# A change to a kernel

A Trainium2 kernel in raw Bass. Each change is traced through the code before it is run; then its result is given, and at the end why.

## The inputs

From the reference program:

~~~python
D_MODEL = 1024
BATCH = 1
SEQ = 512
DEPTH = 1
GRID_W = 64
CTX_LEN = 256
N_MIXERS = 2
N_CONV_LAYERS = (DEPTH + N_MIXERS - 1) // N_MIXERS
N_DELTA_LAYERS = DEPTH // N_MIXERS
CONV_WIDTH = 31
DN_HEADS = 8
DN_HEAD_DIM = D_MODEL // DN_HEADS
DN_SHORT_CONV = 5
DN_CHUNK = 64
N_DIRS = 2
DN_QKV = 3 * D_MODEL
DN_IN = 4 * D_MODEL + 2 * N_DIRS * DN_HEADS
FFN_HIDDEN = 4 * D_MODEL
EPS = 1e-6
DEPTH_2 = 2
N_DIFF_HEADS = 6
DIFF_HEAD_DIM = 64
DIFF_V_DIM = 2 * DIFF_HEAD_DIM
N_FOURIER_GROUPS = 4
FOURIER_GROUP_DIM = 64
ATTN_QK_W = N_DIFF_HEADS * 2 * DIFF_HEAD_DIM
ATTN_V_W = N_DIFF_HEADS * DIFF_V_DIM
FOURIER_W = N_FOURIER_GROUPS * FOURIER_GROUP_DIM
EVEN_IN_W = 2 * ATTN_QK_W + ATTN_V_W + FOURIER_W
EVEN_MIX_W = ATTN_V_W + FOURIER_W
CONV_K = 3
N_EXPERTS = 16
EC_CAPACITY_FACTOR = 2
D_EXPERT = 1024
ROPE_BASE = 10000.0
Q_BLOCK = 128
N_EVEN = (DEPTH_2 + 1) // 2
N_ODD = DEPTH_2 // 2
_drawn_inputs = setup_inputs
def setup_inputs(seed=0):
    out = dict(first_inputs(seed))
    for name, value in second_inputs(seed + 1).items():
        if name != "x":
            out[name + "_2"] = value
    return out
def setup_inputs(seed=0):
    import zlib
    import numpy as np
    out = dict(_drawn_inputs(seed))
    spreads = {}
    factors = {'norm1_g': 8.0,
     'norm2_g': 4.751,
     'conv_b_pw1': 8.0,
     'conv_b_dw': 6.403,
     'conv_ln_g': 8.0,
     'conv_ln_b': 8.0,
     'conv_b_pw2': 6.919,
     'norm_mix_2': 4.344,
     'norm_ffn_2': 5.709,
     'attn_q_norm_2': 8.0,
     'attn_k_norm_2': 8.0,
     'lam_q2_2': 3.125,
     'lam_k2_2': 2.686,
     'attn_subln_2': 8.0}
    for name, (base, spread) in spreads.items():
        noise = np.random.default_rng([zlib.crc32(name.encode()), seed]).standard_normal(out[name].shape)
        drawn = base * np.exp(spread * noise) if base else spread * noise
        out[name] = __import__('jax').numpy.asarray(drawn.astype(out[name].dtype))
    for name, factor in factors.items():
        out[name] = (out[name] * factor).astype(out[name].dtype)
    return out
~~~

## The kernel

This version passes the check below. Parts that the changes do not touch are left out, as marked.

~~~python
from contextlib import ExitStack
import numpy as np
import concourse.bass as bass
from concourse import mybir
F32 = mybir.dt.float32
ALU = mybir.AluOpType
ACT = mybir.ActivationFunctionType
AX = mybir.AxisListType
P = 128
D = 1024
DT = D // P
N = 512
NT = N // P
# ... lines 14 to 16 left out
SEGS = 8
SEG = 64
TAPS = 31
# ... lines 20 to 25 left out
HD = 64
# ... lines 27 to 30 left out
H = N // 2
# ... lines 32 to 39 left out
MOD_SUMS = {3: (3, 1), 4: (3, 2), 5: (4, 1), 6: (5, 1), 7: (6, 1), 8: (7, 1), 9: (8, 1)}
# ... lines 41 to 51 left out
COL = {}
# ... lines 53 to 60 left out
    COL[_n] = _at
    _at += _w
VEC_ROWS = [128, 123, 48 + 2 * TAPS, 128, 128, TAPS]
KCOL = {}
# ... lines 65 to 69 left out
KW = _at
K_FIRST = KCOL["upto"][0]
# ... lines 72 to 85 left out
    row, col = np.arange(N) // 64, np.arange(N) % 64
# ... lines 87 to 101 left out
def block_kernel(nc, A, out):
    def blk(w, r0, c0):
        return w[r0:r0 + D, c0:c0 + N].rearrange("(k p) n -> p k n", p=P)
    mods = [A["w_mod"][0], A["ada_w_2"][0], A["ada_w_2"][1]]
# ... lines 106 to 112 left out
    def add(src, release, slot=None):
        n = len(stream)
        stream.append((src, n % RING if slot is None else slot))
        owner_release.append(release)
# ... lines 117 to 127 stand in the diff
        if j == 0:
            T_TAPS = tiles(["dve"])
        if j % 2:
            T_CV[j - 1] = tiles(["act"])
    T_CV[DT - 1] = tiles(["act"])
    pw1_rows = A["conv_w_pw1"][0].rearrange("(k p) n -> p k n", p=P)
# ... lines 134 to 139 stand in the diff
    B_PW2 = [add(blk(A["conv_w_pw2"][0], 0, b * N), ("tile_done", T_PW2 + 4 * b + 4)) for b in range(2)]
    T_W1, T_W2 = {}, {}
# ... lines 142 to 145 left out
    for kind, i in MLP_LOADS:
# ... lines 147 to 153 left out
                release = ("tile_done", T_W2[half] + 4 * nh + 3) if kq else ("w2_half", 2 * half + nh + 1)
            B_W[i] = add(src, release, 2 + i % 2)
        else:
            rnd, q = 3 + i // 4, i % 4
            B_MOD.setdefault(rnd, []).append(add(blk(mods[rnd // 3], 0, (rnd % 3) * 2048 + q * N), ("mod_part", i + 1),
                                                 4 + i % 2))
    T_C = tiles(["act"] * 4)
# ... lines 161 to 180 left out
    FIRST = len(stream)
# ... lines 182 to 184 left out
    T_H, T_AFF, T_POS, T_LG = {}, {}, {}, {}
# ... lines 186 to 192 left out
    for part, half in UNITS:
# ... lines 194 to 201 left out
    SECOND = len(stream)
# ... lines 203 to 223 left out
    with ExitStack() as ctx:
        def sb(name, shape, dt=F32):
            return ctx.enter_context(nc.sbuf_tensor(name, shape, dt))
        S = {}
# ... lines 228 to 230 left out
        psum = ctx.enter_context(nc.psum_tensor("psum", [P, 8, 512], F32))
        STAT, MISC = 6, 7
        SCATTER = (6, 7, 4)
        ring = sb("ring", [P, RING * BLK])
        xT = sb("xT", [P, DT, N])
        hT = sb("hT", [P, DT, N])
        arena = sb("arena", [P, 12288])
        K = sb("K", [P, KW])
        vecT = sb("vecT", [P, 5 * P + TAPS])
        cpad = sb("cpad", [P, DT, 32])
        mod_rows = sb("mod_rows", [P, N])
        mod_raw = sb("mod_raw", [P, 9, 2, 16])
        modv = sb("modv", [P, 4, 48])
        gain = sb("gain", [P, 8, DT])
        gain1 = sb("gain1", [P, DT])
        sq = sb("sq", [P, 2, N])
        rms = sb("rms", [P, N])
        rstd = sb("rstd", [P, N])
# ... lines 249 to 254 stand in the diff
        gqk = sb("gqk", [P, 3])
        g_row = sb("g_row", [P, 2, HD])
        qk_ms = sb("qk_ms", [P, 15, 8])
# ... lines 258 to 269 left out
        ident, upto = const("ident"), const("upto")
# ... lines 271 to 282 left out
        def carve(base, at, *shape):
            n = int(np.prod(shape))
            v = base[:, at:at + n]
            if len(shape) == 2:
                v = v.rearrange("p (a b) -> p a b", a=shape[0])
            if len(shape) == 3:
                v = v.rearrange("p (a b c) -> p a b c", a=shape[0], b=shape[1])
            return v
# ... lines 291 to 298 left out
        x_tok = hT[:, :, :].rearrange("p a b -> p (a b)").rearrange("p (t d) -> p t d", t=NT)
# ... lines 300 to 315 left out
        x_ms, x_rms, x_inv = (carve(ntok, 16 + 8 * m, 2, NT) for m in range(3))
# ... lines 317 to 368 left out
        out_tok = carve(arena, 0, NT, D)
        def quarters(half):
            return half.rearrange("s (k p) -> s p k", k=4)
# ... lines 372 to 378 stand in the diff
            "sq_ready", "sq_used", "rms_ready", "scaled", "h_ready",
# ... lines 380 to 393 left out
        FREE = {"act": S["act_free"], "dve": S["dve_free"]}
        def emptied(t0):
            return lambda j: (FREE[tile_free[t0 + j][0]], tile_free[t0 + j][1])
# ... lines 397 to 435 left out
        def arrived(eng, n):
# ... lines 437 to 444 stand in the diff
        HALF_ORDER = [(j, half) for js, half in ((0, 0), (0, 1), (4, 1), (4, 0)) for j in range(js, js + 4)]
        SUMMED = {NORM2: DT - 1, FFN0: DT - 1, MIX1: 5, FFN1: 4}
        ROUTED = (FFN0, FFN1)
        ROUTE_GAIN = (4, 6)
        ROUTE_MOD = (1, 3)
# ... lines 450 to 453 left out
        def _(sp):
# ... lines 455 to 507 left out
                sp.wait_ge(S["tile_done"], (T_U[len(UNITS) - 1] if layer else T_WO + 4) + 4)
# ... lines 509 to 548 left out
            def load_small():
                for m, name in enumerate(("lam_q1_2", "lam_k1_2", "lam_q2_2", "lam_k2_2")):
                    sp.dma_start(lam_in[:, m, :], A[name][0].partition_broadcast(P)).then_inc(S["small_in"], 16)
                for m, name in enumerate(("attn_q_norm_2", "attn_k_norm_2")):
                    sp.dma_start(g_row[:, m, :], A[name][0].partition_broadcast(P)).then_inc(S["small_in"], 16)
                for layer in range(2):
# ... lines 555 to 561 stand in the diff
                    sp.dma_start(K[:, K_FIRST:K_LAST], A["const_k"][:, K_FIRST:K_LAST]).then_inc(S["const_rest"], 16)
                    load_taps()
                if n == 12:
                    load_small()
                if n == B_IN[1]:
                    sp.wait_ge(S["mlp_part"], 22 + 12 + 5 + 3)
                    sp.dma_start(ctx_tok[:, :, :], A["ctx_2"][0].rearrange("(t p) d -> p t d", p=P))\
                        .then_inc(S["ctx_in"], 16)
# ... lines 570 to 583 left out
        def _(pool):
            link_n = [0]
            def link(ins):
                link_n[0] += 1
                ins.then_inc(S["pool_link"], 1)
                pool.wait_ge(S["pool_link"], link_n[0])
            pool.memset(cpad[:, :, :], 0.0).then_inc(S["pads_zero"], 1)
            pool.memset(eps[:, :], EPS).then_inc(S["pads_zero"], 1)
            pool.memset(one[:, :], 1.0).then_inc(S["pads_zero"], 1)
            pool.memset(eps_v[:, :], EPS * P).then_inc(S["pads_zero"], 1)
            pool.memset(arena[:, 0:2 * UREP], 0.0).then_inc(S["pads_zero"], 1)
# ... lines 595 to 600 stand in the diff
                    ins = pool.tensor_tensor(modv[:, v, 16 * r:16 * r + 16], mod_raw[:, rnd, m, :], bias, ALU.add)
                    if v == slots[-1]:
                        ins.then_inc(S["mod_ready"], 1)
                    else:
                        link(ins)
                pool.wait_ge(S["mod_ready"], rnd + 1)
            def sum_squares(n, heads=False):
                for j in range(1, SUMMED[n]):
                    g = DT * n + j - (DT - SUMMED[MIX1] if n > MIX1 else 0)
                    pool.wait_ge(S["sq_ready"], g + 1)
                    if j == 1:
                        pool.wait_ge(S["scaled"], DT * SCALES[n])
# ... lines 613 to 615 left out
                            pool.wait_ge(S["o_ready"], HEADS)
                        pool.tensor_tensor(rms[:, :], sq[:, 0, :], sq[:, 1, :], ALU.add).then_inc(S["sq_used"], 2)
# ... lines 618 to 624 stand in the diff
                link(pool.tensor_scalar(gain1[:, :], modv[:, v, part:part + 8], 1.0, None, ALU.add))
                made.append(len(made) + 1)
# ... lines 627 to 633 stand in the diff
            pool.tensor_tensor(feature_w[:, :, 1], final_g, final_g, ALU.mult).then_inc(S["feature_w"], 1)
            pool.wait_ge(S["feature_w"], 2)
# ... lines 636 to 638 left out
            pool.wait_ge(S["const_rest"], 16)
            for m, j in enumerate(PE_CONV):
                if m >= 2:
# ... lines 642 to 648 stand in the diff
            mod_bias(2)
            made.append(len(made) + 1)
            pool.tensor_tensor(gain[:, 7, :], modv[:, 0, 16:24], vecT[:, COL["b_pw2"]:COL["b_pw2"] + 8], ALU.mult)\
                .then_inc(S["gains"], 1)
# ... lines 653 to 660 left out
                    pool.tensor_tensor(gain[:, 2, :], gain[:, 2, :], final_g, ALU.mult).then_inc(S["gains"], 1)
# ... lines 662 to 693 left out
            for m in range(2):
                pool.tensor_tensor(rope_cos[m], wave_cos, g_row[:, m, :].unsqueeze(1).to_broadcast([P, NT, HD]), ALU.mult)\
                    .then_inc(S["rope_tab"], 1)
                own, sin, g = (x.rearrange("p t (a b c) -> p t a b c", a=2, b=2) for x in
# ... lines 698 to 701 left out
            for layer in range(2):
                sum_squares(ROUTED[layer], layer == 0)
                if layer == 0:
# ... lines 705 to 710 stand in the diff
                rows(act, vec_rows[at:at + w, 0, :], A[name][0].rearrange("(r p) -> r p", p=P))
            for name, at in (("c_ctx_2", 16), ("final_g", 40)):
                rows(act, vec_rows[at:at + 8, 0, :], A[name].rearrange("(r p) -> r p", p=P))
# ... lines 714 to 723 left out
            def link(ins):
                link_n[0] += 1
                ins.then_inc(S["act_link"], 1)
                act.wait_ge(S["act_link"], link_n[0])
            def squares(n, src, ready, width=N, js=range(DT), order=None):
                for j in js:
                    g = DT * n + (j if order is None else order) - (DT - SUMMED[MIX1] if n > MIX1 else 0)
                    act.wait_ge(*ready(j))
                    if g >= 2:
                        act.wait_ge(S["sq_used"], g - 1)
# ... lines 734 to 741 stand in the diff
                for j in range(SUMMED[MIX1], DT):
                    act.wait_ge(*ready(j))
                    act.activation(late_sq[j - SUMMED[MIX1]], xT[:, j, :], ACT.Square).then_inc(S["late_sq"], 1)
            def token_root(n):
                if n == NORM2:
                    act.wait_ge(S["sq_used"], DT * NORM2 + DT)
                else:
                    act.wait_ge(S["n_ms"], 1)
                act.activation(n_tok[:, 0, :], psum[:, STAT, 0:NT], ACT.Sqrt, bias=eps[:, 0:1])\
                    .then_inc(S["rms_ready"], 1)
# ... lines 752 to 756 left out
            def shift(n, dst, bias, func=ACT.Identity):
                for j in range(DT):
                    act.wait_ge(S["scaled"], DT * SCALES[n] + j + 1)
                    act.activation(dst[:, j, :], dst[:, j, :], func, bias=bias[:, j:j + 1]).then_inc(S["h_ready"], 1)
            def mod_row(s):
                act.wait_ge(S["mod_row"], s + 1)
                act.activation(mod_rows[:, :], psum[:, MISC, :], ACT.Copy, scale=1.0 if s < 3 else float(P))\
                    .then_inc(S["mod_row_sb"], 1)
            def mod_turned(s):
                act.wait_ge(S["mod_turned"], s + 1)
                rnd, cond = MOD_SUMS.get(s, (s, 1))
                view = psum[:, MISC, :].rearrange("p (j q c) -> p q j c", j=4, q=4)
                act.activation(mod_raw[:, rnd, cond - 1, :].rearrange("p (q j) -> p q j", q=4), view[:, :, :, 0], ACT.Copy)\
# ... lines 770 to 784 stand in the diff
                    act.wait_ge(S["tile_done"], t + 1)
                    if j - 2 in PE_CONV:
                        act.wait_ge(S["u_ready"], PE_CONV.index(j - 2) + 1)
# ... lines 788 to 795 stand in the diff
                for r in (2, 3):
# ... lines 797 to 800 left out
            def conv_out(j):
                t = T_CV[j]
                act.wait_ge(S["tile_done"], t + 1)
                act.activation(cv[:, j, :], psum[:, t % 6, :], ACT.Identity,
                               bias=vecT[:, COL["b_dw"] + j:COL["b_dw"] + j + 1]).then_inc(FREE["act"], 1)
            for m in range(4):
# ... lines 807 to 812 stand in the diff
            mod_row(1)
# ... lines 814 to 817 left out
            act.activation(tmp[:, 0, :], psum[:, STAT, :], ACT.Copy).then_inc(S["mean_sb"], 1)
# ... lines 819 to 824 left out
            for j in range(DT):
                t = T_PW2 + j
                act.wait_ge(S["tile_done"], t + 1)
                if j >= 2:
                    act.wait_ge(S["x_pw2"], j - 1)
                act.activation(tmp[:, j % 2, :], psum[:, t % 6, :], ACT.Identity, bias=gain[:, 7, j:j + 1],
                               scale=modv[:, 0, 16 + j:17 + j]).then_inc(FREE["act"], 1)
# ... lines 832 to 865 left out
                    act.wait_ge(S["tile_done"], t + 2)
# ... lines 867 to 897 left out
            act.wait_ge(S["tile_done"], T_W1[1] + 16)
# ... lines 899 to 921 left out
                act.wait_ge(S["tile_done"], T_C + m + 1)
# ... lines 923 to 936 left out
                act.wait_ge(S["tile_done"], t + 1)
# ... lines 938 to 993 left out
                act.wait_ge(S["tile_done"], T_IC[3] + t + 1)
# ... lines 995 to 998 left out
            act.wait_ge(S["tile_done"], T_IU[3] + 2)
# ... lines 1000 to 1005 left out
                        act.wait_ge(S["tile_done"], T_F1 + 3)
# ... lines 1007 to 1009 left out
                    act.wait_ge(S["tile_done"], t + 1)
# ... lines 1011 to 1077 left out
                    act.wait_ge(S["tile_done"], t + 1)
# ... lines 1079 to 1137 left out
                    act.wait_ge(S["tile_done"], t + 2)
# ... lines 1139 to 1151 left out
        def _(pe):
# ... lines 1153 to 1157 left out
            def dense(t, w, col, src, kts, width=N, start=True, stop=True, ready=None):
                bank = psum[:, t % 6, :]
                for k in range(kts):
                    if ready is not None:
                        pe.wait_ge(*(ready(k) if callable(ready) else (S[ready[0]], ready[1] + k + 1)))
                    ins = pe.matmul(bank[:, 0:width], w[:, k, col:col + P], src(k), start=start and k == 0,
                                    stop=stop and k == kts - 1)
                return ins
# ... lines 1166 to 1172 left out
                ins.then_inc(S["tile_done"], 1)
            def norm_stat(n, width=N, js=range(DT)):
                for j in js:
                    if n and j == 0:
                        pe.wait_ge(S["rms_ready"], n)
                    g = DT * n + j
                    pe.wait_ge(S["sq_ready"], g + 1)
                    ins = pe.matmul(psum[:, STAT, 0:width], const("ones_d"), sq[:, g % 2, 0:width], start=j == 0,
                                    stop=j == DT - 1)
                    ins.then_inc(S["sq_used"], 1)
# ... lines 1183 to 1252 left out
                    ins.then_inc(S["tile_done"], 1)
            def x_stat(src, tile, tts, w, last=False):
                for m, tt in enumerate(tts):
# ... lines 1256 to 1259 left out
                    else:
                        ins = pe.matmul(at, src[:, P * m:P * m + P], feature_w[:, tile, :], start=False, stop=last,
                                        skip_group_check=True)
                return ins
            def x_widen(which):
                bank = (MISC, STAT)[which]
# ... lines 1266 to 1269 left out
            def router_shift(layer):
                pe.wait_ge(S["mod_ready"], 9)
                pe.wait_ge(S["small_in"], 16 * 8)
                for k in range(DT):
                    col = modv[:, ROUTE_MOD[layer], 24 + k:25 + k].to_broadcast([P, P])
# ... lines 1275 to 1280 left out
                for q in range(4):
                    for k in range(4):
                        ins = pe.matmul(psum[32 * q:32 * q + 32, MISC, 2 * E + 8 * k:2 * E + 8 * k + 8],
                                        ident.rearrange("p (m k) -> p k m", k=4)[:, k, :], affine[:, :, :, q],
# ... lines 1285 to 1294 stand in the diff
                    for q in range(4):
                        ins = pe.matmul(psum[32 * q:32 * q + 32, MISC, :], cpad[:, k, :], w[:, k % 2, q * N:(q + 1) * N],
                                        start=k == 0, stop=k == DT - 1, skip_group_check=True)
                ins.then_inc(S["mod_row"], 1)
            def mod_sum(s):
                rnd, cond = MOD_SUMS[s]
                pe.wait_ge(S["mod_raw_ready"], s)
                pe.wait_ge(S["mod_part"], 4 * (rnd - 2))
# ... lines 1303 to 1305 left out
                ins.then_inc(S["mod_row"], 1)
            def mod_turn(rnd):
                pe.wait_ge(S["mod_row_sb"], rnd + 1)
                for j in range(4):
                    ins = pe.transpose(psum[:, MISC, j * P:(j + 1) * P], mod_rows[:, j * P:(j + 1) * P], ident)
                ins.then_inc(S["mod_turned"], 1)
# ... lines 1312 to 1332 stand in the diff
                bank = begin(t).rearrange("p (s w) -> p s w", s=SEGS)
# ... lines 1334 to 1336 left out
                for g in range(ROUNDS):
                    for c in range(SHIFTS):
                        ins = pe.matmul(bank[32 * c:32 * c + 32, :, :], taps[m % 2][:, g, c, :],
                                        u[:, c, :, SHIFTS * g:SHIFTS * g + SEG], start=g == 0, stop=g == ROUNDS - 1,
                                        skip_group_check=True)
                ins.then_inc(S["tile_done"], 1)
            def conv_mean(j):
# ... lines 1344 to 1347 left out
                return pe.matmul(psum[:, STAT, :], const("ones_d"), cv[:, j, :], start=j == 0, stop=j == DT - 1)
# ... lines 1349 to 1362 stand in the diff
                if m:
# ... lines 1364 to 1372 left out
            for j in range(DT):
# ... lines 1374 to 1378 left out
                dense(t, w, (j % 4) * P, lambda k: hT[:, k, :], DT,
                      ready=("h_ready", 8) if j == 0 else None).then_inc(S["tile_done"], 1)
# ... lines 1381 to 1413 left out
                product(t, s2, t2[0], True).then_inc(S["tile_done"], 1)
# ... lines 1415 to 1422 left out
                product(t + 1, w_quarter(slot, 1, 0), hT[:, 4:8, 0:H]).then_inc(S["tile_done"], 1)
# ... lines 1424 to 1427 left out
                product(t + 2, w_quarter(slot, 1, 1), t4[0]).then_inc(S["tile_done"], 1)
                after(at + 5)
                pe.wait_ge(S["mlp_read"], 2 * unit + 2)
                product(t + 3, s4, hT[:, 4:8, H:N]).then_inc(S["tile_done"], 1)
# ... lines 1432 to 1457 left out
                        ins.then_inc(S["tile_done"], 1)
# ... lines 1459 to 1471 left out
                        ins.then_inc(S["tile_done"], 1)
# ... lines 1473 to 1477 left out
                    product(t + 2, w_quarter(slots[kq], 1, 1), t4[kq]).then_inc(S["tile_done" if kq else "w2_half"], 1)
# ... lines 1479 to 1481 left out
                    product(t + 3, sums[kq][2], hid_quarter(kq, 1, 1)).then_inc(S["tile_done" if kq else "mlp_part"], 1)
# ... lines 1483 to 1499 left out
            ins.then_inc(S["x_ms"], 1)
            pe.wait_ge(S["ctx_scaled"], CT)
            for m in range(4):
                bank = begin(T_C + m)
                for i in range(2):
                    for t in range(CT):
                        ins = pe.transpose(bank[:, NC * i + P * t:NC * i + P * t + P],
# ... lines 1507 to 1513 stand in the diff
                pe.wait_ge(S["qk_roped"], roped)
                if n >= 2:
                    pe.wait_ge(S["qk_done"], n - 1)
                elif n == 0:
                    pe.wait_ge(S["scaled"], DT * SCALES[MIX0] + DT)
# ... lines 1519 to 1528 left out
            def in_context(b):
                w, t = arrived(pe, B_IN[b]), T_IC[b]
                for m in range(CT):
                    own = hcT[:, :, P * m:P * m + P]
# ... lines 1533 to 1539 left out
                        by_tokens(t + m, own, w).then_inc(S["tile_done"], 1)
                if b == 1:
                    ins.then_inc(S["tile_done"], 1)
# ... lines 1543 to 1560 left out
                in_product(t, in_h[1], s2, True).then_inc(S["tile_done"], 1)
# ... lines 1562 to 1567 left out
                in_product(t + 1, hT[:, 4:8, 0:H], w_quarter(slot, 1, 0)).then_inc(S["tile_done"], 1)
# ... lines 1569 to 1571 left out
                in_product(t + 2, in_h[3], w_quarter(slot, 1, 1)).then_inc(S["tile_done"], 1)
# ... lines 1573 to 1575 left out
                in_product(t + 3, hT[:, 4:8, H:N], s4).then_inc(S["tile_done"], 1)
# ... lines 1577 to 1584 left out
                ins.then_inc(S["tile_done"], 1)
# ... lines 1586 to 1589 left out
                ins.then_inc(S["tile_done"], 1)
# ... lines 1591 to 1597 left out
                ins.then_inc(S["tile_done"], 1)
# ... lines 1599 to 1601 left out
                by_tokens(T_Q + tt, hT[:, :, tt * P:(tt + 1) * P], w).then_inc(S["tile_done"], 1)
# ... lines 1603 to 1618 left out
                ins.then_inc(S["tile_done"], 1)
# ... lines 1620 to 1633 left out
                ins.then_inc(S["tile_done"], 1)
# ... lines 1635 to 1687 left out
                    ins.then_inc(S["tile_done"], 1)
# ... lines 1689 to 1754 left out
                ins.then_inc(S["tile_done"], 1)
# ... lines 1756 to 1921 left out
                product(t, wsum[(3 * u + 1) % 4], h2, True).then_inc(S["tile_done"], 1)
# ... lines 1923 to 1935 left out
                product(t + 1, w_quarter(slot, 1, 0), src[:, 4:8, 0:H]).then_inc(S["tile_done"], 1)
# ... lines 1937 to 1941 left out
                product(t + 2, w_quarter(slot, 1, 1), h4).then_inc(S["tile_done"], 1)
# ... lines 1943 to 1951 left out
                product(t + 3, wsum[(3 * u + 2) % 4], src[:, 4:8, H:N]).then_inc(S["tile_done"], 1)
# ... lines 1953 to 1966 left out
        def _(dve):
            link_n = [0]
            def link(ins):
                link_n[0] += 1
# ... lines 1971 to 1978 stand in the diff
                    dve.wait_ge(S["gains"], made)
                for j in range(DT):
                    ins = dve.scalar_tensor_tensor(out=dst[:, j, :], in0=src[:, j, :], scalar=gains[:, j:j + 1],
                                                   in1=rstd[:, 0:width], op0=ALU.mult, op1=ALU.mult)
                    ins.then_inc(S["scaled"], 1)
            def token_inverse(n):
                dve.wait_ge(S["rms_ready"], n + 1)
                dve.reciprocal(n_tok[:, 1, :], n_tok[:, 0, :]).then_inc(S["n_inv"], 1)
# ... lines 1987 to 2011 left out
            def vec(name, off=0):
                return vecT[:, COL[name] + off:COL[name] + off + 8]
            def add_to_x(t, g, j):
                dve.wait_ge(S["tile_done"], t + 1)
                dve.scalar_tensor_tensor(out=xT[:, j, :], in0=psum[:, t % 6, :], scalar=g[:, j:j + 1],
                                         in1=xT[:, j, :], op0=ALU.mult, op1=ALU.add).then_inc(FREE["dve"], 1)
            dve.memset(vec_rows[96:128, 4, 96:128], 0.0).then_inc(S["tap_pad"], 1)
            for name in ("a_ready", "y_dve", "acc_added"):
                dve.sem_inc(S[name], 1)
# ... lines 2021 to 2032 stand in the diff
                dve.wait_ge(*emptied(T_PW1[j])(1))
                if m >= 2:
                    dve.wait_ge(S["tile_done"], T_CV[PE_CONV[m - 2]] + 1)
# ... lines 2036 to 2062 left out
            dve.wait_ge(S["tile_done"], T_TAPS + 1)
            for g in range(2, 6):
                w = VEC_ROWS[g]
                ins = dve.tensor_copy(vecT[:, g * P:g * P + w], psum[:, T_TAPS % 6, (g - 2) * P:(g - 2) * P + w])
                if g < 5:
                    link(ins)
            ins.then_inc(FREE["dve"], 1)
# ... lines 2070 to 2075 stand in the diff
                else:
                    own_conv(j)
# ... lines 2078 to 2082 left out
            for j in range(DT):
                dve.wait_ge(FREE["act"], tile_free[T_PW2 + j][1])
                dve.tensor_tensor(xT[:, j, :], xT[:, j, :], tmp[:, j % 2, :], ALU.add).then_inc(S["x_pw2"], 1)
# ... lines 2086 to 2094 left out
            for m in range(2):
                dve.tensor_tensor_reduce(out=lam_pr[:, :], in0=lam_in[:, 2 * m, :], in1=lam_in[:, 2 * m + 1, :],
                                         scale=1.0, scalar=0.0, op0=ALU.mult, op1=ALU.add,
# ... lines 2098 to 2167 left out
                dve.wait_ge(S["tile_done"], t + 1)
# ... lines 2169 to 2187 left out
                dve.wait_ge(S["tile_done"], t + 3)
                dve.tensor_tensor(hid[:, 4 * v + 2:4 * v + 4, 0:H], um, bank_pair(t + 2), ALU.add).then_inc(FREE["dve"], 1)
                mod_steps(7 if unit == 0 else 2)
                dve.wait_ge(S["tile_done"], t + 4)
# ... lines 2192 to 2212 left out
                dve.wait_ge(S["tile_done"], t + 1)
# ... lines 2214 to 2229 left out
                dve.wait_ge(S["tile_done"], t + 2)
# ... lines 2231 to 2233 left out
                dve.wait_ge(S["tile_done"], t + 3)
# ... lines 2235 to 2252 left out
                dve.wait_ge(S["tile_done"], t + 4)
                gated_to_x(bank_pair(t + 3), 4 * nh, H, (None, FREE["dve"]))
            for half in range(2):
                for v in range(4):
                    w1_outputs(half, v)
# ... lines 2258 to 2272 stand in the diff
            dve.wait_ge(S["lam_exp"], 1)
            link(dve.tensor_tensor(lam[:, 4:5], lam[:, 3:4], lam[:, 2:3], ALU.subtract))
# ... lines 2275 to 2286 left out
                dve.wait_ge(S["tile_done"], T_IU[b])
# ... lines 2288 to 2341 left out
                dve.wait_ge(S["tile_done"], t + 1)
# ... lines 2343 to 2351 left out
                dve.wait_ge(S["tile_done"], t + 3)
# ... lines 2353 to 2358 left out
                dve.wait_ge(S["tile_done"], t + 4)
# ... lines 2360 to 2386 left out
            for kind, i, t in in_tiles:
                if kind == "f":
                    dve.wait_ge(S["tile_done"], t + 1)
# ... lines 2390 to 2392 left out
                    dve.tensor_tensor(f_odd[:, i, :], fT[:, i, 1:H], late, ALU.subtract).then_inc(S["f_folded"], 1)
# ... lines 2394 to 2400 stand in the diff
            dve.wait_ge(S["x_scaled"], DT)
            dve.wait_ge(S["tile_done"], T_F1 + 1)
            dve.tensor_copy(dft_cos, psum[:, T_F1 % 6, :].rearrange("p (a b) -> p a b", a=2)).then_inc(FREE["dve"], 1)
            dve.wait_ge(S["tile_done"], T_F1 + 2)
            dve.tensor_copy(dft_mid, psum[0:1, (T_F1 + 1) % 6, 0:H]).then_inc(FREE["dve"], 1)
            def token_waves_out(ft):
                dve.wait_ge(S["tile_done"], T_F2 + ft + 1)
# ... lines 2408 to 2483 left out
                dve.wait_ge(S["tile_done"], T_LG[layer] + 1)
# ... lines 2485 to 2495 left out
                dve.wait_ge(S["tile_done"], t + 1)
# ... lines 2497 to 2518 left out
                dve.wait_ge(S["tile_done"], t + 1)
# ... lines 2520 to 2627 left out
                dve.wait_ge(S["tile_done"], t + 1)
# ... lines 2629 to 2645 left out
                    dve.wait_ge(S["tile_done"], t + 2)
                    fold(z11, bank_pair(t + 1)).then_inc(FREE["dve"], 1)
                dve.wait_ge(S["tile_done"], t + 3)
# ... lines 2649 to 2652 left out
                dve.wait_ge(S["tile_done"], t + 4)
# ... lines 2654 to 2690 left out
                dve.wait_ge(S["tile_done"], t + 1)
# ... lines 2692 to 2703 left out
                dve.wait_ge(S["tile_done"], t + 2)
                out_to_x(bank_pair(t + 1), 4 * b, 0, FREE["dve"])
                dve.wait_ge(S["x_out"], 2 * b + 1)
                dve.wait_ge(S["tile_done"], t + 3)
# ... lines 2708 to 2710 left out
                dve.wait_ge(S["tile_done"], t + 4)
# ... lines 2712 to 2720 left out
                dve.wait_ge(S["tile_done"], t + 1)
# ... lines 2722 to 2731 left out
    const_k, dft_n = constants()
# ... lines 2733 to 2742 left out
~~~

## The check

Each version is built for the chip and then run in the instruction-level simulator with its race detector on. The run must end, and the outputs must be finite and agree with the reference within bounds. A version can fail by a data race, a semaphore race, a deadlock, NaN or inf, wrong values, a read of memory that it has not written, or a refusal by the build. The simulator fills memory that was never written with NaN and refuses most reads of bytes that still belong to an earlier tile.

## Change 1, to the kernel above

~~~diff
--- before.py
+++ after.py
@@ -117,11 +117,13 @@
         return n
     def add_mod(rnd):
         a, part = divmod(rnd, 3)
-        return [add(mods[a][256 * b:256 * b + 256, 2048 * part:2048 * part + 2048].rearrange("(k p) n -> p k n", p=P),
+        return [add(mods[a][:, 2048 * part:2048 * part + 2048].rearrange("(p k) n -> p k n", k=DT)[:, 2 * b:2 * b + 2, :],
                     ("mod_row", rnd + 1)) for b in range(4)]
     T_X = tiles(["dve"] * 8)
     T_V = tiles(["dve"])
-    B_MOD = {0: add_mod(0)}
+    B_MOD = {}
+    B_SCALE = [add(mods[0][:, D:2 * D].rearrange("(p k) n -> p k n", k=DT)[:, 4 * b:4 * b + 4, :], ("row_raw", 1))
+               for b in range(2)]
     T_PW1, T_CV, B_PW1 = {}, {}, {}
     for j in range(DT):
         T_PW1[j] = tiles(["act"] * 2)
@@ -134,6 +136,9 @@
     for b in range(4):
         B_PW1[b] = add([pw1_rows[:, :, 256 * b + D * (1 - m):256 * b + D * (1 - m) + 256] for m in range(2)],
                        ("tile_done", T_PW1[2 * b + 1] + 2))
+        if b == 0:
+            B_MOD[0] = [add(mods[0][:, 0:D].rearrange("(p k) n -> p k n", k=DT)[:, 4 * m:4 * m + 4, :], ("mod_row", 1))
+                        for m in range(2)]
     B_MOD[1] = add_mod(1)
     B_MOD[2] = add_mod(2)
     T_PW2 = tiles(["act"] * 8)
@@ -249,6 +254,8 @@
         tmp = sb("tmp", [P, 2, N])
         eps = sb("eps", [P, 1])
         n_tok = sb("n_tok", [P, 2, NT])
+        c_own = sb("c_own", [P, DT])
+        pw1_bias = sb("pw1_bias", [P, 4])
         ntok = sb("ntok", [P, 48])
         one = sb("one", [P, 1])
         eps_v = sb("eps_v", [P, 1])
@@ -372,7 +379,7 @@
         landed = [sem(f"landed{i}") for i in range(RING)]
         down_landed = sem("down_landed")
         for name in (
-            "vec_in", "taps_in", "x_in", "ctx_in", "const_in", "const_rest", "small_in", "stored",
+            "vec_in", "taps_in", "x_in", "c_own", "row_raw", "row_sb", "row_turned", "pw1_bias", "ctx_in", "const_in", "const_rest", "small_in", "stored",
             "tile_done", "act_free", "dve_free", "act_link", "dve_link", "pool_link", "pads_zero",
             "tap_pad", "taps_ready", "c_silu", "mod_part", "w2_half", "mod_row",
             "mod_row_sb", "mod_turned", "mod_raw_ready", "mod_ready",
@@ -437,8 +444,8 @@
             slot, value = landed_at[n]
             eng.wait_ge(landed[slot], value)
             return slot_like(slot, stream[n][0])
-        NORM1, LN, NORM2, FFN0, MIX1, FFN1 = range(6)
-        MIX0 = "mix0"
+        LN, NORM2, FFN0, MIX1, FFN1 = range(5)
+        NORM1, MIX0 = "norm1", "mix0"
         BIASED = {NORM1: 0, LN: 1, MIX0: 2}
         SCALES = {NORM1: 0, LN: 1, NORM2: 2, MIX0: 2, FFN0: 3, MIX1: 3, FFN1: 3}
         IN_HALVES = {NORM2: 0, MIX1: 1}
@@ -555,7 +562,6 @@
                     sp.dma_start(rw[:, layer, :, :], A["router_w_2"][layer].rearrange("(k p) e -> p k e", p=P))\
                         .then_inc(S["small_in"], 16)
             sp.dma_start(x_tok[:, :, :], A["x"][0].rearrange("(t p) d -> p t d", p=P)).then_inc(S["x_in"], 16)
-            sp.dma_start(K[:, 0:K_FIRST], A["const_k"][:, 0:K_FIRST]).then_inc(S["const_in"], 16)
             for n in range(FIRST):
                 load(n)
                 if n == 4:
@@ -595,6 +601,11 @@
             def mod_bias(rnd):
                 a, r = divmod(rnd, 3)
                 pool.wait_ge(S["mod_raw_ready"], rnd + 1 if rnd < 3 else rnd + 2)
+                if rnd == 0:
+                    link(pool.tensor_tensor(modv[:, 0, 0:8], mod_raw[:, 0, 0, 0:8], mod_raw[:, 0, 0, 8:16], ALU.add))
+                    pool.tensor_tensor(modv[:, 0, 0:8], modv[:, 0, 0:8], vecT[:, COL["b_mod0"]:COL["b_mod0"] + 8], ALU.add)\
+                        .then_inc(S["mod_ready"], 1)
+                    return
                 bias = vecT[:, COL[f"b_mod{a}"] + 16 * r:COL[f"b_mod{a}"] + 16 * r + 16]
                 slots = [1, 2] if rnd == 3 else [(0, 1, 3)[a]]
                 for m, v in enumerate(slots):
@@ -618,7 +629,7 @@
                     else:
                         pool.tensor_tensor(rms[:, :], rms[:, :], sq[:, g % 2, :], ALU.add).then_inc(S["sq_used"], 1)
                     pool.wait_ge(S["sq_used"], g + 1)
-            made = []
+            made = [1]
             def make_gain(n, v, part, g):
                 if made:
                     pool.wait_ge(S["gains"], made[-1])
@@ -627,7 +638,6 @@
                 pool.tensor_tensor(gain[:, n, :], gain1[:, :], vecT[:, COL[g[0]] + g[1]:COL[g[0]] + g[1] + 8],
                                    ALU.mult).then_inc(S["gains"], 1)
             mod_bias(0)
-            make_gain(0, 0, 8, ("norm1_g", 0))
             final_g = vecT[:, COL["final_g"]:COL["final_g"] + 8]
             pool.wait_ge(S["const_in"], 16)
             pool.tensor_copy(feature_w[:, :, 0], const("ones_d")[:, 0:DT]).then_inc(S["feature_w"], 1)
@@ -642,7 +652,7 @@
                     pool.wait_ge(S["tile_done"], T_CV[PE_CONV[m - 2]] + 1)
                 elif m == 0:
                     pool.wait_ge(*emptied(T_TAPS)(0))
-                    pool.wait_ge(S["sq_used"], DT)
+                    pool.wait_ge(S["x_ms"], 1)
                 w = w_dw[:, :, SHIFTS * j:SHIFTS * j + SHIFTS].unsqueeze(3).to_broadcast([P, ROUNDS, SHIFTS, 32])
                 pool.tensor_tensor(taps[m % 2], stack, w, ALU.mult).then_inc(S["taps_ready"], 1)
             mod_bias(1)
@@ -705,6 +715,8 @@
                     sum_squares(MIX1, True)
         @block.scalar
         def _(act):
+            act.dma_start(K[:, 0:K_FIRST], A["const_k"][:, 0:K_FIRST]).then_inc(S["const_in"], 16)
+            act.dma_start(c_own[:, :], A["c"][0].rearrange("(p k) -> p k", k=DT)).then_inc(S["x_in"], 16)
             for name, at in (("c", 0), ("c_2", 8), ("norm2_g", 32), ("norm1_g", 24), ("conv_b_pw1", 48),
                              ("conv_b_dw", 64), ("conv_ln_g", 72), ("conv_ln_b", 80), ("conv_b_pw2", 88)):
                 w = A[name].shape[1] // P
@@ -734,8 +746,7 @@
                     act.activation(sq[:, g % 2, 0:width], src[:, j, :], ACT.Square).then_inc(S["sq_ready"], 1)
             def root(n, width=N):
                 act.wait_ge(S["sq_used"], DT * n + DT)
-                if n:
-                    act.wait_ge(S["scaled"], DT * SCALES[n])
+                act.wait_ge(S["scaled"], DT * SCALES[n])
                 act.activation(rms[:, 0:width], psum[:, STAT, 0:width], ACT.Sqrt, bias=eps[:, 0:1])\
                     .then_inc(S["rms_ready"], 1)
             def late_squares(ready):
@@ -770,15 +781,23 @@
                     .then_inc(S["mod_raw_ready"], 1)
             act.sem_inc(S["y_act"], 1)
             act.wait_ge(S["pads_zero"], 5)
-            squares(NORM1, xT, emptied(T_X))
-            root(NORM1)
+            act.wait_ge(S["x_in"], 32)
+            act.activation(cpad[:, :, 0], c_own[:, :], ACT.Silu).then_inc(S["c_own"], 1)
+            for t in range(NT):
+                ins = act.activation(carve(arena, 6656 + D * t, D), x_tok[:, t, :], ACT.Square,
+                                     accum_out=n_tok[:, 0, t:t + 1])
+            ins.then_inc(S["x_ms"], 1)
+            act.wait_ge(S["x_ms"], 1)
+            act.activation(n_tok[:, 0, :], n_tok[:, 0, :], ACT.Sqrt, scale=1.0 / D, bias=eps[:, 0:1]).then_inc(S["x_rms"], 1)
+            act.wait_ge(S["row_raw"], 1)
+            act.activation(mod_rows[:, :], psum[:, MISC, :], ACT.Copy).then_inc(S["row_sb"], 1)
             act.wait_ge(*emptied(T_V)(0))
-            act.activation(cpad[:, :, 0:3], vecT[:, 0:24].rearrange("p (i k) -> p k i", i=3), ACT.Silu)\
+            act.activation(cpad[:, :, 1:3], vecT[:, 8:24].rearrange("p (i k) -> p k i", i=2), ACT.Silu)\
                 .then_inc(S["c_silu"], 1)
             mod_row(0)
             mod_turned(0)
-            act.wait_ge(S["mod_ready"], 1)
-            shift(NORM1, hT, modv[:, 0, 0:8])
+            act.wait_ge(S["row_raw"], 2)
+            act.activation(mod_rows[:, 0:H], psum[:, STAT, 0:H], ACT.Copy).then_inc(S["row_sb"], 1)
             def pw1(j):
                 for m, dst in enumerate((glu_s, glu_a)):
                     t = T_PW1[j] + m
@@ -788,8 +807,12 @@
                     elif j >= 2:
                         act.wait_ge(S["u_own"], DVE_CONV.index(j - 2) + 1)
                     col = COL["b_pw1"] + (8 if m == 0 else 0) + j
+                    bias = vecT[:, col:col + 1]
+                    if j < 2:
+                        act.wait_ge(S["pw1_bias"], 1)
+                        bias = pw1_bias[:, 2 * m + j:2 * m + j + 1]
                     act.activation(dst[:, j % 2, :], psum[:, t % 6, :], ACT.Sigmoid if m == 0 else ACT.Identity,
-                                   bias=vecT[:, col:col + 1]).then_inc(FREE["act"], 1)
+                                   bias=bias).then_inc(FREE["act"], 1)
             def spread(m):
                 u = urep[m % 2]
                 act.wait_ge(S["u_base"], m + 1)
@@ -807,6 +830,9 @@
                 pw1(2 * m)
                 spread(m)
                 pw1(2 * m + 1)
+                if m == 0:
+                    act.wait_ge(S["mod_ready"], 1)
+                    shift(NORM1, hT, modv[:, 0, 0:8])
                 conv_out(2 * m)
                 if m == 3:
                     spread(4)
@@ -1285,10 +1311,7 @@
                                         start=True, stop=True, skip_group_check=True)
                 ins.then_inc(S["router_shift"], 1)
             def mod_gemv(rnd):
-                if rnd == 0:
-                    pe.wait_ge(S["c_silu"], 1)
-                else:
-                    pe.wait_ge(S["mod_raw_ready"], rnd)
+                pe.wait_ge(S["mod_raw_ready"], rnd)
                 for k in range(DT):
                     if k % 2 == 0:
                         w = arrived(pe, B_MOD[rnd][k // 2])
@@ -1312,21 +1335,52 @@
             for name in ("up_done", "down_half", "down_done", "gselT_done"):
                 pe.sem_inc(S[name], 1)
             pe.wait_ge(S["const_in"], 16)
-            pe.wait_ge(S["x_in"], 16)
+            pe.wait_ge(S["x_in"], 32)
+            def half_gemv(bs):
+                for k in range(4 * bs[0], 4 * bs[-1] + 4):
+                    w = arrived(pe, (B_SCALE, B_MOD[0])[len(bs) - 1][k // 4])
+                    for h in range(2):
+                        q = 2 * (k % 2) + h
+                        ins = pe.matmul(psum[32 * q:32 * q + 32, MISC, :], cpad[:, k, :], w[:, k % 4, h * N:(h + 1) * N],
+                                        start=k < 2, stop=k >= DT - 2, skip_group_check=True)
+                return ins
+            def turn_rows(n, js):
+                pe.wait_ge(S["row_sb"], n)
+                bank = (MISC, STAT)[n - 1]
+                for j in js:
+                    ins = pe.transpose(psum[:, bank, j * P:(j + 1) * P], mod_rows[:, j * P:(j + 1) * P], ident)
+                ins.then_inc(S["row_turned"], 1)
+            def shift_bias():
+                pe.wait_ge(S["mod_ready"], 1)
+                pe.wait_ge(S["scaled"], DT)
+                w = arrived(pe, B_PW1[0])
+                for k in range(DT):
+                    for m in range(2):
+                        q = 2 * (k % 2) + m
+                        ins = pe.matmul(psum[32 * q:32 * q + 32, STAT, 0:H], modv[:, 0, k:k + 1].to_broadcast([P, 32]),
+                                        w[m][:, k, :], start=k < 2, stop=k >= DT - 2, skip_group_check=True)
+                ins.then_inc(S["row_raw"], 1)
             for j in range(DT):
                 turn_tile(T_X + j, [(x_tok[:, t, j * P:(j + 1) * P], P) for t in range(NT)])
-            norm_stat(NORM1)
+                if j == 5:
+                    pe.wait_ge(S["c_own"], 1)
+                    half_gemv((0,))
+            pe.wait_ge(S["x_inv"], 1)
+            for tt in range(NT):
+                ins = pe.matmul(psum[:, STAT, tt * P:(tt + 1) * P], n_tok[:, 1, tt:tt + 1].to_broadcast([P, P]), ident,
+                                start=True, stop=True, skip_group_check=True)
+            ins.then_inc(S["x_wide"], 1)
             pe.wait_ge(S["vec_in"], 16 * N_VEC)
             turn_tile(T_V, [(vec_rows[0:VEC_ROWS[g], g, :], VEC_ROWS[g]) for g in (0, 1)])
-            mod_gemv(0)
-            mod_turn(0)
-            def pw1(j):
+            half_gemv((1,)).then_inc(S["row_raw"], 1)
+            turn_rows(1, range(4))
+            def pw1(j, ms=(0, 1)):
                 w = arrived(pe, B_PW1[j // 2])
-                for m in range(2):
+                for m in ms:
                     t = T_PW1[j] + m
                     begin(t)
-                    dense(t, w[m], (j % 2) * P, lambda k: hT[:, k, :], DT,
-                          ready=("h_ready", 0) if j == 0 and m == 0 else None).then_inc(S["tile_done"], 1)
+                    ready = ("scaled" if j == 0 else "h_ready", 0) if j in (0, 2) and m == 0 else None
+                    dense(t, w[m], (j % 2) * P, lambda k: hT[:, k, :], DT, ready=ready).then_inc(S["tile_done"], 1)
             def conv(j):
                 t, m = T_CV[j], PE_CONV.index(j)
                 u = urep[m % 2]
@@ -1349,14 +1403,23 @@
             for m in range(4):
                 pw1(2 * m)
                 if m == 0:
+                    pe.wait_ge(S["c_silu"], 1)
+                    pe.wait_ge(S["gains"], 1)
+                    half_gemv((0, 1)).then_inc(S["mod_row"], 1)
                     pe.wait_ge(S["taps_in"], 16 * N_TAPS)
                     pe.wait_ge(S["tap_pad"], 1)
                     turn_tile(T_TAPS, [(vec_rows[0:VEC_ROWS[g], g, :], VEC_ROWS[g]) for g in range(2, 6)])
+                    mod_turn(0)
+                    pw1(1, (0,))
+                    shift_bias()
+                    pw1(1, (1,))
+                    turn_rows(2, range(2))
                 if m == 2:
-                    pe.wait_ge(S["rms_ready"], 1)
+                    pe.wait_ge(S["pw1_bias"], 1)
                 if m >= 2:
                     conv_mean(2 * m - 3)
-                pw1(2 * m + 1)
+                if m:
+                    pw1(2 * m + 1)
                 conv(2 * m)
                 if m == 3:
                     mod_gemv(1)
@@ -1507,7 +1570,7 @@
                                            ctx_tok[:, t, (2 * m + i) * P:(2 * m + i + 1) * P], ident)
                 ins.then_inc(S["tile_done"], 1)
                 if m == 1:
-                    pe.wait_ge(S["x_inv"], 1)
+                    pe.wait_ge(S["x_inv"], 2)
                     x_widen(0)
             def turn_head(n):
                 roped, parts, dst, g = TURNS[n]
@@ -1971,8 +2034,7 @@
                 ins.then_inc(S["dve_link"], 1)
                 dve.wait_ge(S["dve_link"], link_n[0])
             def scale(n, src, dst, gains, width=N, made=0):
-                if n:
-                    dve.wait_ge(S["scaled"], DT * SCALES[n])
+                dve.wait_ge(S["scaled"], DT * SCALES[n])
                 dve.wait_ge(S["rms_ready"], n + 1)
                 link(dve.reciprocal(rstd[:, 0:width], rms[:, 0:width]))
                 if made:
@@ -2021,12 +2083,25 @@
             for j in range(DT):
                 dve.wait_ge(S["tile_done"], T_X + j + 1)
                 dve.tensor_copy(xT[:, j, :], psum[:, (T_X + j) % 6, :]).then_inc(FREE["dve"], 1)
+            dve.wait_ge(S["x_rms"], 1)
+            dve.reciprocal(n_tok[:, 1, :], n_tok[:, 0, :]).then_inc(S["x_inv"], 1)
             dve.wait_ge(S["tile_done"], T_V + 1)
             dve.tensor_copy(vecT[:, 0:P + VEC_ROWS[1]], psum[:, T_V % 6, 0:P + VEC_ROWS[1]]).then_inc(FREE["dve"], 1)
             dve.wait_ge(*emptied(T_V)(0))
             dve.tensor_copy(gqk[:, 1:2], vecT[:, COL["k_g"]:COL["k_g"] + 1])
             link(dve.tensor_scalar(gqk[:, 2:3], vecT[:, COL["subln"]:COL["subln"] + 1], 1.0 - LAM_INIT, None, ALU.mult))
-            scale(NORM1, xT, hT, gain[:, 0, :], made=1)
+            dve.wait_ge(S["row_turned"], 1)
+            part = psum[:, MISC, :].rearrange("p (j b h c) -> p b h j c", j=4, b=2, h=2)[:, :, :, :, 0]
+            scale_v = modv[:, 0, 8:16].rearrange("p (h j) -> p h j", h=2)
+            link(dve.tensor_tensor(scale_v, part[:, 0], vec("b_mod0", 8).rearrange("p (h j) -> p h j", h=2), ALU.add))
+            link(dve.tensor_tensor(scale_v, scale_v, part[:, 1], ALU.add))
+            dve.scalar_tensor_tensor(out=gain[:, 0, :], in0=modv[:, 0, 8:16], scalar=one[:, 0:1], in1=vec("norm1_g"),
+                                     op0=ALU.add, op1=ALU.mult).then_inc(S["gains"], 1)
+            dve.wait_ge(S["gains"], 1)
+            dve.wait_ge(S["x_wide"], 1)
+            for j in range(DT):
+                dve.scalar_tensor_tensor(out=hT[:, j, :], in0=xT[:, j, :], scalar=gain[:, 0, j:j + 1], in1=psum[:, STAT, :],
+                                         op0=ALU.mult, op1=ALU.mult).then_inc(S["scaled"], 1)
             def glu(j):
                 m = PE_CONV.index(j)
                 u = urep[m % 2]
@@ -2070,6 +2145,14 @@
             dve.wait_ge(*emptied(T_TAPS)(0))
             link(dve.memset(upad[:, :, 0:PAD], 0.0))
             link(dve.memset(upad[:, :, PAD + SEG:UPAD], 0.0))
+            dve.wait_ge(S["row_turned"], 2)
+            b_pw1 = vecT[:, COL["b_pw1"]:COL["b_pw1"] + 16].rearrange("p (m k) -> p m k", m=2)
+            part = psum[:, STAT, 0:H].rearrange("p (j b m c) -> p b m j c", j=2, b=2, m=2)[:, :, :, :, 0]
+            for m in range(2):
+                own = pw1_bias[:, 2 * m:2 * m + 2]
+                link(dve.tensor_tensor(own, part[:, 0, m], b_pw1[:, 1 - m, 0:2], ALU.add))
+                ins = dve.tensor_tensor(own, own, part[:, 1, m], ALU.add)
+            ins.then_inc(S["pw1_bias"], 1)
             for j in range(DT):
                 if j in PE_CONV:
                     glu(j)
@@ -2258,15 +2341,15 @@
                 for nh in range(2):
                     w2_outputs(half, nh)
             means = psum[:, STAT, 0:2 * NT].rearrange("p (t c) -> p c t", c=2)
-            dve.wait_ge(S["x_ms"], 1)
+            dve.wait_ge(S["x_ms"], 2)
             dve.tensor_scalar(x_ms[:, 1, :], means[:, 0, :], EPS, None, ALU.add).then_inc(S["x_ms_sb"], 1)
             dve.wait_ge(S["x_ms_sb"], 1)
             dve.scalar_tensor_tensor(out=x_ms[:, 0, :], in0=x_ms[:, 1, :], scalar=eps[:, 0:1], in1=means[:, 1, :],
                                      op0=ALU.mult, op1=ALU.add).then_inc(S["x_ms_sb"], 1)
-            dve.wait_ge(S["x_rms"], 1)
+            dve.wait_ge(S["x_rms"], 2)
             dve.reciprocal(x_inv, x_rms).then_inc(S["x_inv"], 1)
             dve.wait_ge(S["gains"], 9)
-            dve.wait_ge(S["x_wide"], 1)
+            dve.wait_ge(S["x_wide"], 2)
             for j in range(DT):
                 dve.scalar_tensor_tensor(out=hT[:, j, :], in0=xT[:, j, :], scalar=gain[:, 2, j:j + 1], in1=psum[:, MISC, :],
                                          op0=ALU.mult, op1=ALU.mult).then_inc(S["scaled"], 1)
@@ -2394,7 +2477,7 @@
                     dve.wait_ge(S["f_folded"], 3 * i + 2)
                     dve.tensor_tensor(fT[:, i, 1:H], fT[:, i, 1:H], late, ALU.add).then_inc(S["f_folded"], 1)
                     dve.nop().then_inc(FREE["dve"], 1)
-            dve.wait_ge(S["x_wide"], 2)
+            dve.wait_ge(S["x_wide"], 3)
             for j in range(DT):
                 dve.scalar_tensor_tensor(out=xT[:, j, :], in0=xT[:, j, :], scalar=vecT[:, COL["final_g"] + j:COL["final_g"] + j + 1],
                                          in1=psum[:, STAT, :], op0=ALU.mult, op1=ALU.mult).then_inc(S["x_scaled"], 1)
~~~

### Trace

1. The hunks in order.
- `add_mod`: weight rows viewed `(p k)` instead of `(k p)`. `B_SCALE` gives two blocks `[P,4,1024]`, released by `row_raw` 1.
- `B_MOD[0]`: two blocks, now after `B_PW1[0]`, released by `mod_row` 1.
- Buffers `c_own` [P,8], `pw1_bias` [P,4]; semaphores `c_own`, `row_raw`, `row_sb`, `row_turned`, `pw1_bias`.
- Norm numbers: LN becomes 0, NORM1 a string.
- SP loses the `K` load; ACT's queue issues it, and `c_own` on `x_in`.
- Pool: `mod_bias(0)` fills only `modv[:,0,0:8]`; `made = [1]`; `make_gain(0)` is gone; the first taps wait on `x_ms` 1.
- ACT: token squares into arena 6656 on, Sqrt, `mod_rows` copies, `cpad` in two writes, `pw1` bias for j<2, a late `shift`.
- PE: `half_gemv`, `turn_rows`, `shift_bias`, the widening into STAT, a new order in the m=0 trip.
- DVE: reciprocal, scale vector, gain 0, `hT`, `pw1_bias`; `x_ms`, `x_rms`, `x_inv`, `x_wide` waits go up by one.

2. Stream. Counts: before 4+4+4+4; now 2+1+2+3+4+4, the same 16, so later indices hold. Each block is 4096 fp32 per partition (4·1024, 2·2048, 8·256·2). `RING` is on an omitted line; the explicit slots reach 5. With six slots, load 6 waits `row_raw` 1, load 8 waits the tile of `B_PW1[0]`, load 9 waits `mod_row` 1. `shift_bias` also reads `B_PW1[0]`, but runs before `pw1(1, (1,))`, whose tile is the release. The Trainium skill states that MATMULs complete in program order, so slot 2 is not refilled early.

3. Does the row order match? `c_own` holds c[8p+k]; `cpad[:, k, 0]` takes it; rounds 0, 1, 2 all read weight row 8p+k. Columns 1:3 stay `(k p)`, and the rounds from 3 still load with `blk`, also `(k p)`. Matched.

4. `half_gemv`. For `(0,)` k is 0..3 from `B_SCALE[0]`; for `(1,)` k is 4..7 from `B_SCALE[1]`; for `(0, 1)` k is 0..7 from `B_MOD[0][k//4]`. q = 2(k%2)+h: k=0 starts quadrants 0,1, k=1 starts 2,3, k=6,7 stop. Each quadrant of MISC gets one start. Between the first two calls PE writes banks t%6 and STAT only, so the partial sums stand.

5. Does ACT write `cpad[:, :, 1:3]` under PE, which reads all 32 columns? ACT first passes `act.wait_ge(S["row_raw"], 1)`, raised by the last matmul of the scale gemv. The next PE read follows `pe.wait_ge(S["c_silu"], 1)`. Ordered both ways. Column 0 is written after `pads_zero` 5, which covers the memset, and read after `c_own` 1.

6. Norm by tokens. `x_tok` has token t·128+p. Four Squares accumulate into `n_tok[:,0,t]`; only the last increments `x_ms`, and ACT is strict FIFO by the skill. Sqrt takes scale 1/D and `eps`, written before `pads_zero` 5. DVE inverts after `x_rms`; PE's broadcast matmul against `ident` puts inv[n] on all rows of STAT. `x_tok` is `hT`'s memory: DVE writes `hT` only after `x_wide` 1, which follows the turns on PE and, through `x_inv` and `x_rms`, the Squares on ACT. No race.

7. Scratch at arena 6656..10752. The zeroed part ends at 2·UREP, whose value is omitted, as are the arena carvings. PE reads offsets up to 28+64=92, so 4·8·92·2=5888 is a least size. Should the two overlap, `pads_zero` 5 orders the memset first. Taps wait `x_ms` 1; glu, `cv` and `upad` writes come after tile waits that sit behind `x_inv`. The place of `vec_rows` is unseen and is not guessed at.

8. Scale vector. ACT copies MISC to `mod_rows`, PE turns it back into MISC after `row_sb` 1, DVE reads `(j b h c)` = 4·2·2·32 = 512 with partition block 2b+h, matching q. Index h·4+j is chunk h·512+128j. The links order the two adds and the gain; `one` is ordered through ACT's `pads_zero` wait. PE rewrites MISC only after `gains` 1, so after DVE's reads.

9. Gain count. DVE raises `gains` to 1; can Pool's later increment meet that wait? The next Pool gain needs a later modulation round, whose gemv is issued by PE after `pe.wait_ge(S["gains"], 1)`. `made = [1]` keeps the old numbers. Closed.

10. Shift half. `mod_raw` order (q j) is b0h0, b0h1, b1h0, b1h1, so adding 0:8 to 8:16 sums over b. Pool links the two adds and raises `mod_ready`. `pw1(0)` and `pw1(1)` use unshifted `hT`; W·shift enters through `pw1_bias`. Weight half 0 is the gate (columns from D), matching `b_pw1[:, 1 - m, 0:2]` and ACT's m=0 bias. Columns 256 cover j=0,1. The layout `(j b m c)` is 2·2·2·32=256=H. Values agree.

11. STAT and `mod_rows` reuse. `shift_bias` waits `scaled` 8, after DVE's last STAT read. ACT copies after `row_raw` 2, PE turns after `row_sb` 2, DVE reads after `row_turned` 2, and `conv_mean` starts after `pw1_bias` 1. ACT's second write of `mod_rows` comes after `mod_turn(0)`, earlier than `shift_bias` on PE. Ordered.

12. Does the late `shift` overwrite `hT` under PE? ACT's `pw1(1)` waits both tiles of j=1, and `pw1(0)` those of j=0, before `shift`. PE's `pw1(2)` waits `h_ready` k+1. The later count `("h_ready", 8)` still holds.

13. Is there a cycle? PE tiles: T_X 0..7, T_V 8, PW1[0] 9,10, TAPS 11, PW1[1] 12,13, CV[0] 14. Banks 3,4,5,0,1,2 were last held by tiles 3..8, all freed by DVE, so PE reaches `shift_bias` without ACT freeing a bank. `mod_ready` needs ACT's `mod_turned(0)`, which stands before ACT's `pw1(0)`, and Pool, which waits for nothing later. ACT's `pw1(0)` needs `pw1_bias`; DVE gets there after TAPS and `row_turned` 2, before any glu. No cycle.

14. Renumbering. `sq_used`, `sq_ready` and `rms_ready` all run from n, now one lower with NORM1's increments removed. For LN, n=0: `root` waits `scaled` 8, already reached by the new DVE loop; `scale` does too. `x_in` is waited at 32 by PE and ACT, so both DMAs count in full. The raised waits (`x_ms` 2, `x_rms` 2, `x_inv` 2, `x_wide` 2 and 3) match one extra increment each. Waits on omitted lines cannot be tested.

15. Operands: one PSUM tensor input per DVE instruction, none on Pool, 4-byte dtypes throughout. 48 bytes of new data per partition is small.

16. No fault is found. The riskiest access is DVE writing `hT` over `x_tok`, closed by `dve.wait_ge(S["x_wide"], 1)`; next is the in-place `shift`, closed by ACT's tile waits. What remains is the unseen arena placement and omitted semaphore counts. The forecast is a pass.

Verdict before the run: it passes the check (chance of passing: 82 in 100).

### Result

The version passed the check. It also gave the right result on a Trainium2 chip.

## Why change 1 passed

A near version failed with a semaphore race:

~~~text
SemaphoreRace: PE (I-1981) waits for semaphore $109 x_in >= 16, which can be met by SP (I-52) (incremented it to 16) and also by Activation (I-689) (incremented it to 32): on hardware the wait may pass after either.
~~~

From that version to this one:

~~~diff
--- before.py
+++ after.py
@@ -1336,5 +1336,5 @@
                 pe.sem_inc(S[name], 1)
             pe.wait_ge(S["const_in"], 16)
-            pe.wait_ge(S["x_in"], 16)
+            pe.wait_ge(S["x_in"], 32)
             def half_gemv(bs):
                 for k in range(4 * bs[0], 4 * bs[-1] + 4):
~~~

The count of `x_in` could most easily have broken. It now has two sources on two queues: SP's load of `x_tok`, and the new `act.dma_start(c_own[:, :], ...)`, each with `.then_inc(S["x_in"], 16)`. Nothing orders the two loads. PE then runs `turn_tile(T_X + j, ...)` over `x_tok`.

The near version kept `pe.wait_ge(S["x_in"], 16)`. Its message says that SP (I-52) can meet this wait, and also Activation (I-689): with only the `c_own` load done, PE would pass while `x_tok` may not have landed. The one differing line, `pe.wait_ge(S["x_in"], 32)`, asks for the sum of all increments, so neither load alone can meet it. ACT's own wait before it reads `c_own` and `x_tok` is also 32.

The Trainium skill gives the rule: a DMA posts its 16 in parts as engines finish, so when two DMAs in flight share a semaphore, an intermediate count does not tell which bytes have landed. Only the full total does. Before the change, SP's load alone is printed as raising `x_in`, so 16 was the total.

The passing version ran correctly on the chip; no chip run of the near version is shown.

The trace in hindsight. Step 14 decided it: `x_in` gets 16 from SP and 16 from ACT, and both PE and ACT wait for 32. Two small slips change nothing. Step 1 lists the raised `x_inv` wait under DVE, but it is PE's, `pe.wait_ge(S["x_inv"], 2)`. Step 11 calls the copy after `row_raw` 2 ACT's second write of `mod_rows`; `mod_row(0)` writes it in between, so it is the third, and the order given holds for it. Step 16 ranks `hT` over `x_tok` as riskiest, while the near version failed on the count that step 14 had closed. Step 2 takes six slots though `RING` is left out. Step 7 leaves `UREP`, the arena carvings and `vec_rows` unseen, and its 5888 assumes 4 shifts and 8 rounds. Its remark that `pads_zero` 5 orders the memset first answers only a race: an overlap would leave squares where the zeros were written. Step 14 leaves waits on omitted lines untested. The pass settles these doubts for the simulator, and the chip run gave the right result.

To carry over. When a change adds a second, unordered DMA to a semaphore that another load already raises, check that every wait on it that the second DMA is not ordered after asks for the sum of both increments, including waits on engines that use only one of the loads.
